# A change to a kernel

A Trainium2 kernel in Tile for eight cores. Each change is traced through the code before it is run; then its result is given, and at the end why.

## The inputs

From the reference program:

~~~python
D_MODEL = 1024
BATCH = 1
SEQ = 2048
DEPTH = 1
GRID_W = 64
D_MIX = 1024
EPS = 1e-6
HG_HEADS = 4
HG_DK = 128
HG_DV = 128
HG_KW = HG_HEADS * HG_DK
HG_VW = HG_HEADS * HG_DV
CHUNK = 64
ATT_HEADS = 8
ATT_KV_HEADS = 2
ATT_DH = 64
ATT_GROUP = ATT_HEADS // ATT_KV_HEADS
ATT_QW = ATT_HEADS * ATT_DH
ATT_KVW = ATT_KV_HEADS * ATT_DH
ROPE_THETA = 10000.0
Q_BLOCK = 128
D_IN = 2 * HG_KW + HG_KW + 2 * HG_VW + ATT_QW + 2 * ATT_KVW
D_FF = -(-8 * D_MODEL // (3 * 256)) * 256
kernel_name = "hybrid_hgrn2_axial_gqa_encoder"
_drawn_inputs = setup_float32
def setup_float32(seed: int = 0) -> dict:
    key = jax.random.key(0)
    ks = jax.random.split(key, 16)
    f32 = jnp.float32
    gain = lambda k, shape: 1.0 + 0.02 * jax.random.normal(k, shape, f32)
    return {
        "x": jax.random.normal(ks[0], (BATCH, SEQ, D_MODEL), f32),
        "norm1_w": gain(ks[1], (DEPTH, D_MODEL)),
        "w_in": jax.random.normal(ks[2], (DEPTH, D_MODEL, D_IN), f32) * D_MODEL ** -0.5,
        "lb_logits": 0.5 * jax.random.normal(ks[3], (2, DEPTH + 1, HG_KW), f32),
        "hg_norm_w": gain(ks[4], (DEPTH, HG_DV)),
        "q_norm_w": gain(ks[5], (DEPTH, ATT_DH)),
        "k_norm_w": gain(ks[6], (DEPTH, ATT_DH)),
        "att_norm_w": gain(ks[7], (DEPTH, ATT_QW)),
        "w_out": jax.random.normal(ks[8], (DEPTH, D_MIX, D_MODEL), f32) * D_MIX ** -0.5,
        "norm2_w": gain(ks[9], (DEPTH, D_MODEL)),
        "w_gate_up": jax.random.normal(ks[10], (DEPTH, D_MODEL, 2 * D_FF), f32) * D_MODEL ** -0.5,
        "w_down": jax.random.normal(ks[11], (DEPTH, D_FF, D_MODEL), f32) * D_FF ** -0.5,
        "final_norm_w": gain(ks[12], (D_MODEL,)),
    }
def setup_float32(seed=0):
    import zlib
    import numpy as np
    out = dict(_drawn_inputs(seed))
    spreads = {}
    factors = {'lb_logits': 3.491,
     'hg_norm_w': 7.853,
     'q_norm_w': 4.456,
     'k_norm_w': 4.398,
     'att_norm_w': 4.717,
     'norm2_w': 4.733,
     'final_norm_w': 2.893}
    for name, (base, spread) in spreads.items():
        noise = np.random.default_rng([zlib.crc32(name.encode()), seed]).standard_normal(out[name].shape)
        drawn = base * np.exp(spread * noise) if base else spread * noise
        out[name] = jnp.asarray(drawn.astype(out[name].dtype))
    for name, factor in factors.items():
        out[name] = (out[name] * factor).astype(out[name].dtype)
    return out
def setup_inputs():
    return {k: jnp.asarray(v).astype(jnp.bfloat16) for k, v in setup_float32(0).items()}
~~~

## The kernel

This version passes the check below. Parts that the changes do not touch are left out, as marked.

~~~python
import numpy as np
import concourse.bass as bass
from concourse import mybir
from concourse.kernels.custom_comms.mesh import tile_mesh_allgather_device, tile_mesh_alltoall_device
ACT = mybir.ActivationFunctionType
ALU = mybir.AluOpType
AX = mybir.AxisListType
F32 = mybir.dt.float32
BF = mybir.dt.bfloat16
U8 = mybir.dt.uint8
GROUPS = [list(range(8))]
ROW = ("core_a", "core_b", "hbm")
EPS = 1e-6
def input_shard_spec():
    return {"x": (None, ROW, None)}
def _rope_table():
    t = np.arange(2048)
    freqs = 10000.0 ** (-np.arange(0, 32, 2, dtype=np.float32) / np.float32(32))
    row = (t // 64).astype(np.float32)
    col = (t % 64).astype(np.float32)
    ang = np.concatenate([row[:, None] * freqs, col[:, None] * freqs], axis=-1).astype(np.float32)
    return np.concatenate([np.cos(ang), np.sin(ang)], axis=-1).astype(np.float32)
def _masks():
    s = np.arange(128)[:, None]
    t = np.arange(128)[None, :]
    return np.concatenate([s <= t, s >= t], axis=1).astype(np.uint8)
def kernel(tc, ins, outs):
# ... lines 28 to 34 left out
    rope_dram = nc.inline_tensor(_rope_table(), name="rope_tab")
    mask_dram = nc.inline_tensor(_masks(), name="mask_tab")
    ident_dram = nc.inline_tensor(np.eye(128, dtype=np.float32).astype(mybir.dt.np(BF)) if hasattr(mybir.dt, "np") else _bf_eye(), name="ident_tab")
    pid = nc.sync.partition_id()
    V, S, G, T, D = nc.vector, nc.scalar, nc.gpsimd, nc.tensor, nc.sync
    def bc(ap, shape):
        return ap.to_broadcast(shape)
    from contextlib import ExitStack
    with ExitStack() as st:
        P = st.enter_context(tc.sbuf_pool(name="persist", bufs=1))
        W = st.enter_context(tc.sbuf_pool(name="wts", bufs=1))
        R = st.enter_context(tc.sbuf_pool(name="rot", bufs=2))
        PS = st.enter_context(tc.psum_pool(name="ps", bufs=2))
        eps_t = P.tile([128, 1], F32, name="eps_t")
        V.memset(eps_t[:], EPS)
        warm = P.tile([128, 1], F32, name="warm")
        S.activation(warm[:], eps_t[:], ACT.Tanh)
        x_sb = P.tile([128, 2, 1024], BF, name="x_sb")
        for t in range(2):
            D.dma_start(out=x_sb[:, t, :], in_=x_in[t * 128:(t + 1) * 128, :])
        n1b = P.tile([128, 1024], BF, name="n1b", tag="bw", bufs=1)
        D.dma_start(out=n1b[:], in_=ins["norm1_w"][0].partition_broadcast(128))
        ident = P.tile([128, 128], BF, name="ident")
        D.dma_start(out=ident[:], in_=ident_dram[:, :])
        prow = P.tile([64, 128], BF, name="prow")
        G.memset(prow[:], 0.0)
        S.dma_start(out=prow[0:8, :], in_=ins["norm1_w"][0].rearrange("(k p) -> k p", p=128))
        S.dma_start(out=prow[8:12, :], in_=ins["att_norm_w"][0].rearrange("(k p) -> k p", p=128))
        S.dma_start(out=prow[12:13, :], in_=ins["hg_norm_w"][:, :])
        S.dma_start(out=prow[13:21, :], in_=ins["lb_logits"][0].rearrange("l (h p) -> (l h) p", p=128))
        S.dma_start(out=prow[21:29, :], in_=ins["lb_logits"][1].rearrange("l (h p) -> (l h) p", p=128))
        D1 = dict(tag="u8", bufs=11)
        D2 = dict(tag="d2", bufs=11)
        S.dma_start(out=prow[29:37, :], in_=ins["norm2_w"][0].rearrange("(k p) -> k p", p=128))
        wkv = W.tile([128, 8, 256], BF, name="wkv", **D2)
        D.dma_start(out=wkv[:], in_=w_in[:, :, 3072:3328])
        rope = P.tile([128, 2, 64], F32, name="rope")
        D.dma_start(out=rope[:], in_=rope_dram[bass.ds(pid * 256, 256), :].rearrange("(t p) c -> p t c", p=128))
        qkw = P.tile([128, 2, 64], BF, name="qkw")
        S.dma_start(out=qkw[:, 0, :], in_=ins["q_norm_w"][0].partition_broadcast(128))
        S.dma_start(out=qkw[:, 1, :], in_=ins["k_norm_w"][0].partition_broadcast(128))
        wsec = {}
        def load_sec(name, c0):
            w = W.tile([128, 8, 512], BF, name="w_" + name, **D1)
            D.dma_start(out=w[:], in_=w_in[:, :, c0:c0 + 512])
            wsec[name] = w
        load_sec("ff", 512)
        load_sec("fb", 1024)
        load_sec("uq", 0)
        mask = P.tile([128, 2, 128], U8, name="mask")
        D.dma_start(out=mask[:], in_=mask_dram[:, :].rearrange("p (d t) -> p d t", d=2))
        load_sec("ug", 2048)
        load_sec("aq", 2560)
        load_sec("ui", 1536)
        vr = W.tile([128, 2, 1024], BF, name="vr", **D2)
        vi = vr[:, 0, :].rearrange("p (t f) -> p t f", t=2)
        rmask = vr[:, 1, :]
        mS = W.tile([128, 2, 2, 4, 128], BF, name="mS", **D2)
        ones = P.tile([128, 128], BF, name="ones")
        G.memset(ones[:], 1.0)
        nhalf = P.tile([128, 16], F32, name="nhalf")
# ... lines 96 to 99 left out
        pT_ps = PS.tile([128, 64], BF, name="pT_ps", tag="mm")
        T.transpose(pT_ps[:, 0:64], prow[0:64, :], ident[0:64, 0:64])
        pT = P.tile([128, 37], F32, name="pT")
        V.tensor_copy(out=pT[:], in_=pT_ps[:, 0:37])
        n2w = pT[:, 29:37]
        n1w = pT[:, 0:8]
        attw = pT[:, 8:12]
        hgw_half = P.tile([128, 1], F32, name="hgw_half")
        V.tensor_scalar(out=hgw_half[:], in0=pT[:, 12:13], scalar1=0.5, scalar2=None, op0=ALU.mult)
        lbv = pT[:, 13:29].rearrange("p (d l h) -> p d l h", d=2, l=2)
        lth = P.tile([128, 2, 4], F32, name="lth")
        V.tensor_tensor(out=lth[:], in0=lbv[:, :, 0, :], in1=lbv[:, :, 1, :], op=ALU.subtract)
        S.activation(lth[:], lth[:], ACT.Tanh, scale=0.5)
        Ac = P.tile([128, 2, 4], F32, name="Ac")
        Bc = P.tile([128, 2, 4], F32, name="Bc")
        nAc = P.tile([128, 2, 4], F32, name="nAc")
        V.tensor_scalar(out=Ac[:], in0=lth[:], scalar1=-0.25, scalar2=0.25, op0=ALU.mult, op1=ALU.add)
        V.tensor_scalar(out=Bc[:], in0=lth[:], scalar1=0.25, scalar2=0.75, op0=ALU.mult, op1=ALU.add)
        V.tensor_scalar(out=nAc[:], in0=lth[:], scalar1=0.25, scalar2=-0.25, op0=ALU.mult, op1=ALU.add)
        def rstd_of(dst, ss, n, inv):
            G.tensor_scalar(out=dst, in0=ss, scalar1=inv, scalar2=EPS, op0=ALU.mult, op1=ALU.add)
            G.tensor_tensor(out=dst, in0=dst, in1=nhalf[:, 0:n], op=ALU.pow)
        hT = W.tile([128, 8, 256], BF, name="hT", **D2)
        for t in range(2):
            h = R.tile([128, 1024], BF, name="h", tag="hrow")
            ss = R.tile([128, 1], F32, name="ss1", tag="ss1")
            S.activation(h[:], x_sb[:, t, :], ACT.Square, accum_out=ss[:])
            rs = R.tile([128, 1], F32, name="rs1", tag="rs1")
            rstd_of(rs[:], ss[:], 1, 1.0 / 1024)
            V.scalar_tensor_tensor(out=h[:], in0=x_sb[:, t, :], scalar=rs[:], in1=n1b[:], op0=ALU.mult, op1=ALU.mult)
            hp = PS.tile([128, 8, 128], BF, name="hp", tag="mm")
            for k in range(8):
                T.transpose(hp[:, k, :], h[:, k * 128:(k + 1) * 128], ident[:])
            V.tensor_copy(out=hT[:, 0:4, t * 128:(t + 1) * 128], in_=hp[:, 0:4])
            S.copy(out=hT[:, 4:8, t * 128:(t + 1) * 128], in_=hp[:, 4:8])
        rt = P.tile([128, 2, 2, 4, 32], F32, name="rt")
        for qk in range(2):
            wv = qkw[:, qk, :].rearrange("p (j e) -> p j e", e=2)
            for t in range(2):
                for kind, (cs, e) in enumerate([(0, 0), (1, 1), (1, 0), (0, 1)]):
                    sc = 0.125 if qk == 0 else 1.0
                    V.scalar_tensor_tensor(out=rt[:, t, qk, kind, :], in0=rope[:, t, cs * 32:cs * 32 + 32], scalar=sc,
                                           in1=wv[:, :, e], op0=ALU.mult, op1=ALU.mult)
        def rope_norm(ps_ap, nh, t, qk, dst_view):
            sqx = W.tile([128, 2, 8, 64], F32, name="sqx", **D2)
            sq = sqx[:, 0]
            S.activation(sq[:, 0:nh, :], ps_ap, ACT.Square)
            ssq = R.tile([128, 8], F32, name="ssq", tag="ssq")
            V.tensor_reduce(out=ssq[:, 0:nh], in_=sq[:, 0:nh, :], op=ALU.add, axis=AX.X)
            rq = R.tile([128, 8], F32, name="rq", tag="rq")
            rstd_of(rq[:, 0:nh], ssq[:, 0:nh], nh, 1.0 / 64)
            xn = sqx[:, 1]
            V.tensor_tensor(out=xn[:, 0:nh, :], in0=ps_ap, in1=bc(rq[:, 0:nh].unsqueeze(2), [128, nh, 64]), op=ALU.mult)
            xv = xn[:, 0:nh, :].rearrange("p h (j e) -> p h j e", e=2)
            tmp = W.tile([128, 4, 8, 32], F32, name="ropetmp", **D2)
            for kind, e in enumerate([0, 1, 0, 1]):
                eng = V if kind < 2 else G
                eng.tensor_tensor(out=tmp[:, kind, 0:nh, :], in0=xv[:, :, :, e],
                                  in1=bc(rt[:, t, qk, kind, :].unsqueeze(1), [128, nh, 32]), op=ALU.mult)
            V.tensor_tensor(out=dst_view[:, :, 0:32], in0=tmp[:, 0, 0:nh, :], in1=tmp[:, 1, 0:nh, :], op=ALU.subtract)
            G.tensor_tensor(out=dst_view[:, :, 32:64], in0=tmp[:, 2, 0:nh, :], in1=tmp[:, 3, 0:nh, :], op=ALU.add)
        kvp = P.tile([128, 772], BF, name="kvp")
        KV = P.tile([128, 8, 772], BF, name="KV")
# ... lines 163 to 165 left out
        for t in range(2):
            ps = PS.tile([128, 512], F32, name="kv_ps", tag="pv")
            for k in range(8):
                T.matmul(ps[:, 0:256], lhsT=hT[:, k, t * 128:(t + 1) * 128], rhs=wkv[:, k, :], start=(k == 0), stop=(k == 7))
            kv_ps.append(ps)
        for t in range(2):
            ps = kv_ps[t]
            S.copy(out=vview[:, t, :, 0:64], in_=ps[:, 128:256].rearrange("p (v d) -> p v d", v=2))
            kn = R.tile([128, 2, 64], F32, name="kn", tag="kn", bufs=1)
            rope_norm(ps[:, 0:128].rearrange("p (v d) -> p v d", v=2), 2, t, 1, kn[:])
            kz = R.tile([128, 2, 128], BF, name="kz", tag="kz")
            kT_ps = PS.tile([128, 2, 128], BF, name="kT_ps", tag="mm")
            for v in range(2):
                hi, lo = (slice(0, 64), slice(64, 128)) if v == 0 else (slice(64, 128), slice(0, 64))
                V.tensor_copy(out=kz[:, v, hi], in_=kn[:, v, :])
                V.tensor_tensor(out=kz[:, v, lo], in0=kn[:, v, :], in1=kz[:, v, hi], op=ALU.subtract)
                G.memset(kz[:, v, lo.start:lo.start + 1], 1.0)
                T.transpose(kT_ps[:, v, :], kz[:, v, :], ident[:])
            V.tensor_copy(out=kvp[:, 0:512].rearrange("p (v c) -> p v c", v=2)[:, :, t * 128:(t + 1) * 128], in_=kT_ps[:])
        tile_mesh_allgather_device(tc, KV[:], kvp[:], "R p f -> S p R f", replica_groups=GROUPS)
        def proj_T(name, use):
            for hh in range(2):
                ps = PS.tile([128, 2, 256], F32, name="pT_" + name, tag="st", bufs=4)
                for i in range(2):
                    h = hh * 2 + i
                    for k in range(8):
                        T.matmul(ps[:, i, :], lhsT=wsec[name][:, k, h * 128:(h + 1) * 128], rhs=hT[:, k, :],
                                 start=(k == 0), stop=(k == 7))
                use(slice(hh * 512, hh * 512 + 512), ps[:].rearrange("p h t -> p (h t)"))
        tg = W.tile([128, 2, 1024], F32, name="tg", **D1)
        gg = W.tile([128, 2, 1032], F32, name="gg", **D1)
        bb = W.tile([128, 2, 1024], F32, name="bb", **D1)
        EE = W.tile([128, 4, 1024], BF, name="EE", **D1)
        qk3 = W.tile([128, 4, 1024], BF, name="qk3", **D1)
        sv_all = EE[:].bitcast(F32).rearrange("p a f -> p (a f)").rearrange("p (a f) -> p a f", a=2)
        last = []
        G.memset(gg[:, :, 0:8], 0.0)
        def silu_of(idx):
            def use(cs, ps):
                sv = sv_all[:, idx // 3, cs]
                last.append(S.activation(sv, ps, ACT.Tanh, scale=0.5))
                V.scalar_tensor_tensor(out=qk3[:, idx, cs], in0=sv, scalar=1.0, in1=ps, op0=ALU.add, op1=ALU.mult)
            return use
        for d, name in ((0, "ff"), (1, "fb")):
            proj_T(name, lambda cs, ps: S.activation(tg[:, d, cs], ps, ACT.Tanh, scale=0.5))
        proj_T("uq", silu_of(0))
        proj_T("ug", silu_of(3))
        q_ps = []
        for t in range(2):
            ps = PS.tile([128, 512], F32, name="q_ps", tag="pv")
            for k in range(8):
                T.matmul(ps[:], lhsT=hT[:, k, t * 128:(t + 1) * 128], rhs=wsec["aq"][:, k, :], start=(k == 0), stop=(k == 7))
            q_ps.append(ps)
        for t in range(2):
            ps = PS.tile([128, 512], F32, name="i_ps", tag="mm")
            for k in range(8):
                T.matmul(ps[:], lhsT=hT[:, k, t * 128:(t + 1) * 128], rhs=wsec["ui"][:, k, :], start=(k == 0), stop=(k == 7))
            S.copy(out=vi[:, t, :], in_=ps[:])
        qz = {}
        for t in range(2):
            ps = q_ps[t]
            qn = W.tile([128, 8, 2, 64], BF, name="qn", **D2)
            rope_norm(ps[:].rearrange("p (h d) -> p h d", d=64), 8, t, 0, qn[:, :, 0, :])
            G.tensor_copy(out=qn[:, :, 1, :], in_=qn[:, :, 0, :])
            G.memset(qn[:, 0:4, 1, 0:1], 0.0)
            G.memset(qn[:, 4:8, 0, 0:1], 0.0)
            for v in range(2):
                qT_ps = PS.tile([128, 4, 128], BF, name="qT_ps", tag="mm")
                for g in range(4):
                    T.transpose(qT_ps[:, g, :], qn[:, v * 4 + g, :, :].rearrange("p v d -> p (v d)"), ident[:])
                z = P.tile([128, 4, 128], BF, name=f"qz{t}{v}")
                S.copy(out=z[:], in_=qT_ps[:])
                qz[t, v] = z
        qin = W.tile([128, 2, 1024], BF, name="qin", **D2)
        kin = W.tile([128, 2, 1024], BF, name="kin", **D2)
        qx = W.tile([128, 2, 1024], BF, name="qx", **D2)
        kE = W.tile([128, 2, 1024], BF, name="kE", **D2)
        kp = W.tile([128, 2, 1024], BF, name="kp", **D2)
        qs = W.tile([128, 2, 512], BF, name="qs", **D2)
        with tc.issue_after(last[-1].ins):
            pre = S.preload_act_table_set("natural_log_exp_and_others")
        for d in range(2):
            for h in range(4):
                hs = slice(h * 256, (h + 1) * 256)
                with tc.issue_after(pre.ins):
                    S.activation(gg[:, d, 8 + h * 256:8 + (h + 1) * 256], tg[:, d, hs], ACT.Ln,
                                 bias=Bc[:, d, h:h + 1], scale=Ac[:, d, h:h + 1])
                G.tensor_scalar(out=qk3[:, 1 + d, hs], in0=tg[:, d, hs], scalar1=nAc[:, d, h:h + 1],
                                scalar2=Ac[:, d, h:h + 1], op0=ALU.mult, op1=ALU.add)
        V.tensor_tensor_scan(out=bb[:, 0, :], data0=rmask, data1=gg[:, 0, 8:1032], initial=0.0, op0=ALU.mult, op1=ALU.add)
        V.tensor_tensor_scan(out=bb[:, 1, :], data0=gg[:, 1, 7:1031], data1=rmask, initial=0.0, op0=ALU.add, op1=ALU.mult)
        b4 = bb[:].rearrange("p d (h c t) -> p d h c t", h=4, c=4)
        g4 = gg[:, 1, 8:1032].rearrange("p (h c t) -> p h c t", h=4, c=4)
        ref = P.tile([128, 2, 4, 4], F32, name="ref")
        tot = P.tile([128, 2, 4, 4], F32, name="tot")
        dif = P.tile([128, 2, 4, 4], F32, name="dif")
        V.tensor_copy(out=ref[:, 0], in_=b4[:, 0, :, :, 31])
        V.tensor_copy(out=tot[:, 0], in_=b4[:, 0, :, :, 63])
        V.tensor_copy(out=ref[:, 1], in_=b4[:, 1, :, :, 32])
        V.tensor_tensor(out=tot[:, 1], in0=b4[:, 1, :, :, 63], in1=g4[:, :, :, 63], op=ALU.add)
        for d in range(2):
            bv = bb[:, d, :].rearrange("p (hc t) -> p hc t", t=64)
# ... lines 268 to 270 left out
        V.tensor_tensor(out=dif[:], in0=tot[:], in1=ref[:], op=ALU.subtract)
        sca = P.tile([128, 2, 2, 4, 4], F32, name="sca")
        scb = P.tile([128, 2, 4, 6], F32, name="scb")
        V.memset(scb[:], 0.0)
        pairs = P.tile([128, 2, 4, 4], F32, name="pairs")
        G.memset(pairs[:], 0.0)
        for d in range(2):
# ... lines 278 to 284 left out
            V.tensor_copy(out=kEl[:, :, :, se], in_=lr[:, :, :, se])
            V.tensor_tensor(out=pairs[:, d].rearrange("p h (t i) -> p h t i", i=2)[:, :, :, fi], in0=lr[:, :, :, fi], in1=br[:, :, :, se], op=ALU.add)
            V.tensor_copy(out=qxl[:, :, :, fi], in_=br[:, :, :, fi])
            V.tensor_tensor(out=qxl[:, :, :, se], in0=br[:, :, :, se], in1=to[:, :, :, fi], op=ALU.add)
            V.tensor_copy(out=scb[:, d, :, 2:4], in_=qxl[:, :, t2, :])
            V.tensor_reduce(out=scb[:, d, :, 4:5], in_=to[:, :, t2, :], op=ALU.add, axis=AX.X)
            V.tensor_reduce(out=scb[:, d, :, 5:6], in_=to[:, :, 1 - t2, :], op=ALU.add, axis=AX.X)
            V.tensor_tensor(out=qxl[:, :, t2, :], in0=qxl[:, :, t2, :], in1=bc(scb[:, d, :, 5:6], [128, 4, 2]), op=ALU.add)
            V.tensor_tensor(out=scb[:, d, :, 5:6], in0=scb[:, d, :, 4:5], in1=scb[:, d, :, 5:6], op=ALU.add)
        S.activation(sca[:], sca[:], ACT.Exp)
        S.activation(scb[:], scb[:], ACT.Exp)
        S.activation(pairs[:], pairs[:], ACT.Exp)
        def ck(ap):
            return ap.rearrange("p (hc t) -> p hc t", t=64)
        def per_chunk(ap):
            return bc(ap.rearrange("p h c -> p (h c)").unsqueeze(2), [128, 16, 64])
        kT = W.tile([128, 2, 2, 4, 128], BF, name="kT", **D2)
        for d in range(2):
            S.activation(EE[:, 2 * d, :], bb[:, d, :], ACT.Exp, scale=(1.0 if d == 0 else -1.0))
            V.tensor_tensor(out=kin[:, d, :], in0=qk3[:, 1 + d, :], in1=EE[:, 2 * d + 1, :], op=ALU.mult)
            V.tensor_tensor(out=ck(kE[:, d, :]), in0=ck(kin[:, d, :]), in1=per_chunk(sca[:, 0, d]), op=ALU.mult)
            for t in range(2):
                ps = PS.tile([128, 4, 128], BF, name="kinT", tag="pv")
                for h in range(4):
                    T.transpose(ps[:, h, :], kE[:, d, h * 256 + t * 128:h * 256 + (t + 1) * 128], ident[:])
                S.copy(out=kT[:, d, t], in_=ps[:])
        T0b = W.tile([128, 2, 4, 128], BF, name="T0b", **D2)
        snd = W.tile([128, 8, 66], F32, name="snd", **D2)
        rcx = W.tile([128, 10, 66], F32, name="rcx", **D2)
        snd4 = snd[:].bitcast(BF)[:, :, 0:128].rearrange("p (h f) (d v) -> p d h f v", f=2, d=2)
        sndd = snd[:, :, 64:66].rearrange("p (h f) d -> p d h f", f=2)
        for d in range(2):
            ct = []
            for t in (d, 1 - d):
                ps = PS.tile([128, 4, 128], F32, name="ctr", tag="pv")
                for h in range(4):
                    T.matmul(ps[:, h, :], lhsT=kT[:, d, t, h, :], rhs=vi[:, t, h * 128:(h + 1) * 128],
                             start=(h == 0), stop=True, skip_group_check=True)
                ct.append(ps)
            S.copy(out=T0b[:, d], in_=ct[0][:])
            cs = R.tile([128, 4, 128], F32, name="cs", tag="cs", bufs=1)
# ... lines 326 to 330 left out
        for d in range(2):
# ... lines 332 to 338 left out
            for t in range(2):
                ps = PS.tile([128, 4, 128], F32, name="sc_ps", tag="pv")
# ... lines 341 to 345 left out
        oS = W.tile([128, 1024], F32, name="oS", **D2)
        for hp_ in range(2):
            oT = PS.tile([128, 2, 256], F32, name="oT", tag="pv")
# ... lines 349 to 364 left out
        def pass1(t):
            mx = R.tile([128, 2, 4, 4], F32, name="mx", tag="mx")
            for g in range(4):
                for j in range(4):
                    for v in range(2):
                        s1 = PS.tile([128, 512], F32, name="s1", tag="st", bufs=4)
                        T.matmul(s1[:], lhsT=qz[t, v][:, g, :], rhs=KV[:, 2 * j:2 * j + 2, v * 256:v * 256 + 256], start=True, stop=True)
                        V.tensor_reduce(out=mx[:, v, g, j:j + 1], in_=s1[:], op=ALU.max, axis=AX.X)
                    yield
            nm = R.tile([128, 2, 4], BF, name="nm", tag="nm")
            V.tensor_reduce(out=nm[:], in_=mx[:], op=ALU.max, axis=AX.X, negate=True)
            nms[t] = nm
        def pass2(t):
            nm = nms[t]
            for v in range(2):
                mp = PS.tile([128, 4, 128], F32, name="mp", tag="pv" if t == 0 else "mm")
                for g in range(4):
                    T.matmul(mp[:, g, :], lhsT=bc(nm[:, v, g:g + 1], [128, 128]), rhs=ident[:], start=True, stop=True)
                r = 64 if v == 0 else 0
                S.copy(out=qz[t, v][r:r + 1, :, :], in_=mp[r:r + 1, :, :])
            pv = [PS.tile([128, 4, 65], F32, name="pv", tag="pv") for v in range(2)]
            pvs[t] = pv
            pts = {}
            def scores(kt):
                s, hh = kt // 2, kt % 2
                for v in range(2):
                    sp = PS.tile([128, 512], F32, name="sT", tag="st", bufs=4)
                    T.matmul(sp[:], lhsT=KV[:, s, v * 256 + hh * 128:v * 256 + (hh + 1) * 128],
                             rhs=qz[t, v][:].rearrange("p g q -> p (g q)"), start=True, stop=True)
                    pt = R.tile([128, 4, 128], BF, name="pt", tag="pt", bufs=6)
                    S.activation(pt[:].rearrange("p g q -> p (g q)"), sp[:], ACT.Exp)
                    pts[kt, v] = pt
            def values(kt):
                s, hh = kt // 2, kt % 2
                for v in range(2):
                    for g in range(4):
                        T.matmul(pv[v][:, g, :], lhsT=pts[kt, v][:, g, :],
                                 rhs=KV[:, s, 512 + hh * 130 + v * 65:512 + hh * 130 + (v + 1) * 65],
                                 start=(kt == 0 and g == 0), stop=(kt == 15), skip_group_check=True)
            scores(0)
            yield
            for kt in range(1, 16):
                scores(kt)
                yield
                values(kt - 1)
            values(15)
        def att_out(t):
            pv = pvs[t]
            rl = R.tile([128, 2, 4, 1], F32, name="rl", tag="rl")
            o = R.tile([128, 2, 4, 64], F32, name="oatt", tag="ra", bufs=1)
            for v in range(2):
                V.reciprocal(out=rl[:, v], in_=pv[v][:, :, 64:65])
                V.tensor_tensor(out=o[:, v], in0=pv[v][:, :, 0:64], in1=bc(rl[:, v], [128, 4, 64]), op=ALU.mult)
            of = o[:].rearrange("p v g d -> p (v g d)")
            jk = R.tile([128, 512], BF, name="jk", tag="jb")
            ss = R.tile([128, 1], F32, name="ssa", tag="ssa")
            S.activation(jk[:], of, ACT.Square, accum_out=ss[:])
            rs = R.tile([128, 1], F32, name="rsa", tag="rsa")
            rstd_of(rs[:], ss[:], 1, 1.0 / 512)
            ob = R.tile([128, 512], BF, name="ob", tag="ob")
            V.tensor_scalar(out=ob[:], in0=of, scalar1=rs[:], scalar2=None, op0=ALU.mult)
            ps = PS.tile([128, 4, 128], BF, name="oTp", tag="mm" if t == 0 else "pv")
            for j in range(4):
                T.transpose(ps[:, j, :], ob[:, j * 128:(j + 1) * 128], ident[:])
            V.tensor_tensor(out=mixT[:, t, 4:8, :], in0=ps[:], in1=bc(attw.unsqueeze(2), [128, 4, 128]), op=ALU.mult)
        def run(*streams):
            live = list(streams)
            while live:
                for g in list(live):
                    if next(g, live) is live:
                        live.remove(g)
        p1 = pass1(0)
        for _ in range(6):
            next(p1)
        rcb = rcx[:].bitcast(BF)
        stb = W.tile([128, 8, 2, 64], BF, name="stb", **D2)
        st32 = W.tile([128, 2, 8, 64], F32, name="st32", **D2)
        EG = mybir.EngineType
        man = ExitStack()
        man.enter_context(tc.manual_schedule(engines={EG.DVE, EG.PE, EG.Activation}))
        if True:
            V.memset(st32[:, 0, 0, :], 0.0)
            V.memset(st32[:, 1, 7, :], 0.0)
            for i in range(7):
                r = 7 - i
                V.scalar_tensor_tensor(out=st32[:, 0, i + 1, :], in0=st32[:, 0, i, :], scalar=rcx[:, i + 1, 64:65],
                                       in1=rcb[:, i + 1, 0:64], op0=ALU.mult, op1=ALU.add)
                V.scalar_tensor_tensor(out=st32[:, 1, r - 1, :], in0=st32[:, 1, r, :], scalar=rcx[:, r + 1, 65:66],
                                       in1=rcb[:, r + 1, 64:128], op0=ALU.mult, op1=ALU.add)
            V.tensor_copy(out=stb[:], in_=st32[:].rearrange("p d r v -> p r d v"))
        Sst = W.tile([128, 8, 2, 64], BF, name="Sst", **D2)
# ... lines 456 to 458 left out
        Sv = W.tile([128, 2, 4, 128], BF, name="Sv", **D2)
        mixT = P.tile([128, 2, 8, 128], BF, name="mixT")
        oF = W.tile([128, 1024], F32, name="oF", **D2)
        osq = W.tile([128, 1024], BF, name="osq", **D2)
        rn = W.tile([128, 1024], F32, name="rn", **D2)
        hgw_q = P.tile([128, 1], F32, name="hgw_q")
        V.tensor_scalar(out=hgw_q[:], in0=hgw_half[:], scalar1=0.5, scalar2=None, op0=ALU.mult)
        def hg_out():
            V.tensor_copy(out=Sv[:, 0].rearrange("p h (f v) -> p h f v", f=2),
                          in_=Sst[:, :, 0, :].rearrange("p (h f) v -> p h f v", f=2))
            G.tensor_copy(out=Sv[:, 1].rearrange("p h (f v) -> p h f v", f=2),
                          in_=Sst[:, :, 1, :].rearrange("p (h f) v -> p h f v", f=2))
            yield
            cs2 = [slice(0, 512), slice(512, 1024)]
            oX = [PS.tile([128, 2, 256], F32, name="oX", tag="mm") for _ in range(2)]
            for hp_ in range(2):
                for i in range(2):
                    h = hp_ * 2 + i
                    for d in range(2):
                        T.matmul(oX[hp_][:, i, :], lhsT=Sv[:, d, h], rhs=qx[:, d, h * 256:(h + 1) * 256], start=(d == 0), stop=(d == 1))
                V.tensor_tensor(out=oF[:, cs2[hp_]], in0=oX[hp_][:].rearrange("p h t -> p (h t)"), in1=oS[:, cs2[hp_]], op=ALU.add)
                S.activation(osq[:, cs2[hp_]], oF[:, cs2[hp_]], ACT.Square, scale=0.5)
                yield
            nrm = [PS.tile([128, 512], F32, name="nrm", tag="mm") for _ in range(2)]
            for hp_ in range(2):
                T.matmul(nrm[hp_][:], lhsT=ones[:], rhs=osq[:, cs2[hp_]], start=True, stop=True)
                S.activation(rn[:, cs2[hp_]], nrm[hp_][:], ACT.Ln, scale=1.0 / 128, bias=eps_t[:])
                S.activation(rn[:, cs2[hp_]], rn[:, cs2[hp_]], ACT.Exp, scale=-0.5)
                yield
            for hp_ in range(2):
                V.scalar_tensor_tensor(out=oF[:, cs2[hp_]], in0=oF[:, cs2[hp_]], scalar=hgw_q[:], in1=rn[:, cs2[hp_]], op0=ALU.mult, op1=ALU.mult)
                V.tensor_tensor(out=mixT[:, :, 2 * hp_:2 * hp_ + 2, :].rearrange("p t h s -> p h t s"),
                                in0=oF[:, cs2[hp_]].rearrange("p (h t s) -> p h t s", h=2, t=2),
                                in1=qk3[:, 3, cs2[hp_]].rearrange("p (h t s) -> p h t s", h=2, t=2), op=ALU.mult)
                yield
        fnw = P.tile([128, 1024], BF, name="fnw", tag="bw", bufs=1)
        D.dma_start(out=fnw[:], in_=ins["final_norm_w"][:].partition_broadcast(128))
        wo = []
        for half in range(2):
            w = W.tile([128, 8, 512], BF, name="wo", **D1)
# ... lines 499 to 501 left out
        def load_gu(c):
            w = W.tile([128, 8, 2, 256], BF, name="gu", **D1)
            for j in range(2):
                D.dma_start(out=w[:, :, j, :], in_=w_gu[:, :, j * 2816 + c * 256:j * 2816 + (c + 1) * 256])
            gu[c] = w
# ... lines 507 to 510 left out
        def outproj(t):
            x1t = P.tile([128, 1024], F32, name=f"x1_{t}")
            x1[t] = x1t
            for half in range(2):
                ps = PS.tile([128, 512], F32, name="op", tag="mm")
                for k in range(8):
                    T.matmul(ps[:], lhsT=mixT[:, t, k, :], rhs=wo[half][:, k, :], start=(k == 0), stop=(k == 7))
                V.tensor_tensor(out=x1t[:, half * 512:(half + 1) * 512], in0=ps[:], in1=x_sb[:, t, half * 512:(half + 1) * 512], op=ALU.add)
            h = R.tile([128, 1024], BF, name="h2", tag="hrow")
            ss = R.tile([128, 1], F32, name="ss2", tag="ss1")
            S.activation(h[:], x1t[:], ACT.Square, accum_out=ss[:])
            rs = R.tile([128, 1], F32, name="rs2", tag="rs1")
            rstd_of(rs[:], ss[:], 1, 1.0 / 1024)
            V.tensor_scalar(out=h[:], in0=x1t[:], scalar1=rs[:], scalar2=None, op0=ALU.mult)
            hp = PS.tile([128, 8, 128], BF, name="h2p", tag="mm")
            for k in range(8):
                T.transpose(hp[:, k, :], h[:, k * 128:(k + 1) * 128], ident[:])
            h2 = P.tile([128, 8, 128], BF, name=f"h2T_{t}")
            V.tensor_tensor(out=h2[:], in0=hp[:], in1=bc(n2w.unsqueeze(2), [128, 8, 128]), op=ALU.mult)
            h2T[t] = h2
        acts = {}
        fall = {}
        def gate_up(t):
            act = R.tile([128, 22, 128], BF, name="act", tag="act", bufs=1)
            for c in (range(11) if t == 0 else [2, 3, 4, 5, 6, 7, 8, 9, 10, 0, 1]):
                ps = PS.tile([128, 2, 2, 128], F32, name="gu_ps", tag="mm")
                for j in range(2):
                    for f in range(2):
                        for k in range(8):
                            T.matmul(ps[:, j, f, :], lhsT=gu[c][:, k, j, f * 128:(f + 1) * 128], rhs=h2T[t][:, k, :],
                                     start=(k == 0), stop=(k == 7))
                th = R.tile([128, 2, 128], F32, name="th", tag="th")
                S.activation(th[:], ps[:, 0], ACT.Tanh, scale=0.5)
                sg = R.tile([128, 2, 128], F32, name="sg", tag="sg")
                V.scalar_tensor_tensor(out=sg[:], in0=th[:], scalar=1.0, in1=ps[:, 0], op0=ALU.add, op1=ALU.mult)
                V.tensor_tensor(out=act[:, 2 * c:2 * c + 2, :], in0=sg[:], in1=ps[:, 1], op=ALU.mult)
            acts[t] = act
        def down(t):
            act = acts[t]
            x2 = x1[t]
            ss2 = R.tile([128, 2], F32, name="ssf", tag="ssf")
            for half in range(2):
                ps = PS.tile([128, 512], F32, name="dn_ps", tag="mm")
                for f in range(22):
                    T.matmul(ps[:], lhsT=act[:, f, :], rhs=dn[f // 2][:, f % 2, half * 512:(half + 1) * 512],
                             start=(f == 0), stop=(f == 21))
                hs = slice(half * 512, (half + 1) * 512)
                V.scalar_tensor_tensor(out=x2[:, hs], in0=ps[:], scalar=0.5, in1=x1[t][:, hs], op0=ALU.mult, op1=ALU.add)
                junk = R.tile([128, 512], BF, name="junk3", tag="jb")
                S.activation(junk[:], x2[:, hs], ACT.Square, accum_out=ss2[:, half:half + 1])
            fin = R.tile([128, 1024], BF, name="fin", tag="hrow")
            fall[t] = [W.tile([128, 8, 512], BF, name="fall", **D1) for _ in range(2)]
            ss = R.tile([128, 1], F32, name="ss3", tag="ss1")
            V.tensor_tensor(out=ss[:], in0=ss2[:, 0:1], in1=ss2[:, 1:2], op=ALU.add)
            rs = R.tile([128, 1], F32, name="rs3", tag="rs1")
            rstd_of(rs[:], ss[:], 1, 1.0 / 1024)
            ov = out.rearrange("(r t p) f -> t p r f", t=2, p=128)
            with tc.collective(replica_groups=GROUPS, shared_outs=[f[:] for f in fall[t]], sems=2) as cc:
                for half in range(2):
                    hs = slice(half * 512, (half + 1) * 512)
                    V.scalar_tensor_tensor(out=fin[:, hs], in0=x2[:, hs], scalar=rs[:], in1=fnw[:, hs], op0=ALU.mult, op1=ALU.mult)
                    cc.remote_dma_broadcast_einops(fall[t][half][:], fin[:, hs], remote_sem=cc.sems[half], repeat="R p f -> S p R f")
                for half in range(2):
                    cc.wait_inc(cc.sems[half], 16, acquire=[fall[t][half][:]])
            for half in range(2):
                hs = slice(half * 512, (half + 1) * 512)
                D.dma_start(out=ov[t][:, :, hs], in_=fall[t][half][:])
        run(p1)
        p2 = pass2(0)
        p1 = pass1(1)
        for _ in range(2):
            next(p2)
            next(p1)
        run(hg_out(), p2, p1)
        man.close()
        dn = []
        for c in range(11):
            w = W.tile([128, 2, 1024], BF, name="dn", **D2)
            D.dma_start(out=w[:], in_=w_dn[:, 2 * c:2 * c + 2, :])
            dn.append(w)
        p2 = pass2(1)
        next(p2)
        att_out(0)
        outproj(0)
        run(p2)
# ... lines 596 to 599 left out
        load_gu(0)
        load_gu(1)
        gate_up(1)
        down(1)
def _bf_eye():
    import ml_dtypes
    return np.eye(128).astype(ml_dtypes.bfloat16)
~~~

## The check

Each version is built for the chip and then run in the instruction-level simulator with its race detector on. The run must end, and the outputs must be finite and agree with the reference within bounds. A version can fail by a data race, a semaphore race, a deadlock, NaN or inf, wrong values, a read of memory that it has not written, or a refusal by the build. The simulator fills memory that was never written with NaN and refuses most reads of bytes that still belong to an earlier tile. Tile gives a tile its slot at its first write; tiles of one tag take their slots in the order in which the code first writes them, while other ready work may be reordered; a deadlock over slots is found when the kernel is built.

## Change 1, to the kernel above

~~~diff
--- before.py
+++ after.py
@@ -58,34 +58,32 @@
         D.dma_start(out=ident[:], in_=ident_dram[:, :])
         prow = P.tile([64, 128], BF, name="prow")
         G.memset(prow[:], 0.0)
-        S.dma_start(out=prow[0:8, :], in_=ins["norm1_w"][0].rearrange("(k p) -> k p", p=128))
-        S.dma_start(out=prow[8:12, :], in_=ins["att_norm_w"][0].rearrange("(k p) -> k p", p=128))
-        S.dma_start(out=prow[12:13, :], in_=ins["hg_norm_w"][:, :])
-        S.dma_start(out=prow[13:21, :], in_=ins["lb_logits"][0].rearrange("l (h p) -> (l h) p", p=128))
-        S.dma_start(out=prow[21:29, :], in_=ins["lb_logits"][1].rearrange("l (h p) -> (l h) p", p=128))
         D1 = dict(tag="u8", bufs=11)
         D2 = dict(tag="d2", bufs=11)
-        S.dma_start(out=prow[29:37, :], in_=ins["norm2_w"][0].rearrange("(k p) -> k p", p=128))
         wkv = W.tile([128, 8, 256], BF, name="wkv", **D2)
         D.dma_start(out=wkv[:], in_=w_in[:, :, 3072:3328])
-        rope = P.tile([128, 2, 64], F32, name="rope")
-        D.dma_start(out=rope[:], in_=rope_dram[bass.ds(pid * 256, 256), :].rearrange("(t p) c -> p t c", p=128))
-        qkw = P.tile([128, 2, 64], BF, name="qkw")
-        S.dma_start(out=qkw[:, 0, :], in_=ins["q_norm_w"][0].partition_broadcast(128))
-        S.dma_start(out=qkw[:, 1, :], in_=ins["k_norm_w"][0].partition_broadcast(128))
         wsec = {}
         def load_sec(name, c0):
             w = W.tile([128, 8, 512], BF, name="w_" + name, **D1)
             D.dma_start(out=w[:], in_=w_in[:, :, c0:c0 + 512])
             wsec[name] = w
         load_sec("ff", 512)
+        qkw = P.tile([128, 2, 64], BF, name="qkw")
+        D.dma_start(out=qkw[:, 0, :], in_=ins["q_norm_w"][0].partition_broadcast(128))
+        D.dma_start(out=qkw[:, 1, :], in_=ins["k_norm_w"][0].partition_broadcast(128))
+        rope = P.tile([128, 2, 64], F32, name="rope")
+        D.dma_start(out=rope[:], in_=rope_dram[bass.ds(pid * 256, 256), :].rearrange("(t p) c -> p t c", p=128))
         load_sec("fb", 1024)
+        D.dma_start(out=prow[13:29, :], in_=ins["lb_logits"].rearrange("d l (h p) -> (d l h) p", p=128))
+        D.dma_start(out=prow[8:12, :], in_=ins["att_norm_w"][0].rearrange("(k p) -> k p", p=128))
+        D.dma_start(out=prow[12:13, :], in_=ins["hg_norm_w"][:, :])
+        D.dma_start(out=prow[29:37, :], in_=ins["norm2_w"][0].rearrange("(k p) -> k p", p=128))
+        load_sec("aq", 2560)
         load_sec("uq", 0)
+        load_sec("ug", 2048)
+        load_sec("ui", 1536)
         mask = P.tile([128, 2, 128], U8, name="mask")
         D.dma_start(out=mask[:], in_=mask_dram[:, :].rearrange("p (d t) -> p d t", d=2))
-        load_sec("ug", 2048)
-        load_sec("aq", 2560)
-        load_sec("ui", 1536)
         vr = W.tile([128, 2, 1024], BF, name="vr", **D2)
         vi = vr[:, 0, :].rearrange("p (t f) -> p t f", t=2)
         rmask = vr[:, 1, :]
@@ -97,25 +95,6 @@
         G.memset(mS[:], 0.0)
         G.memset(rmask, 1.0)
         G.memset(rmask.rearrange("p (c t) -> p c t", t=64)[:, :, 0:1], 0.0)
-        pT_ps = PS.tile([128, 64], BF, name="pT_ps", tag="mm")
-        T.transpose(pT_ps[:, 0:64], prow[0:64, :], ident[0:64, 0:64])
-        pT = P.tile([128, 37], F32, name="pT")
-        V.tensor_copy(out=pT[:], in_=pT_ps[:, 0:37])
-        n2w = pT[:, 29:37]
-        n1w = pT[:, 0:8]
-        attw = pT[:, 8:12]
-        hgw_half = P.tile([128, 1], F32, name="hgw_half")
-        V.tensor_scalar(out=hgw_half[:], in0=pT[:, 12:13], scalar1=0.5, scalar2=None, op0=ALU.mult)
-        lbv = pT[:, 13:29].rearrange("p (d l h) -> p d l h", d=2, l=2)
-        lth = P.tile([128, 2, 4], F32, name="lth")
-        V.tensor_tensor(out=lth[:], in0=lbv[:, :, 0, :], in1=lbv[:, :, 1, :], op=ALU.subtract)
-        S.activation(lth[:], lth[:], ACT.Tanh, scale=0.5)
-        Ac = P.tile([128, 2, 4], F32, name="Ac")
-        Bc = P.tile([128, 2, 4], F32, name="Bc")
-        nAc = P.tile([128, 2, 4], F32, name="nAc")
-        V.tensor_scalar(out=Ac[:], in0=lth[:], scalar1=-0.25, scalar2=0.25, op0=ALU.mult, op1=ALU.add)
-        V.tensor_scalar(out=Bc[:], in0=lth[:], scalar1=0.25, scalar2=0.75, op0=ALU.mult, op1=ALU.add)
-        V.tensor_scalar(out=nAc[:], in0=lth[:], scalar1=0.25, scalar2=-0.25, op0=ALU.mult, op1=ALU.add)
         def rstd_of(dst, ss, n, inv):
             G.tensor_scalar(out=dst, in0=ss, scalar1=inv, scalar2=EPS, op0=ALU.mult, op1=ALU.add)
             G.tensor_tensor(out=dst, in0=dst, in1=nhalf[:, 0:n], op=ALU.pow)
@@ -126,7 +105,8 @@
             S.activation(h[:], x_sb[:, t, :], ACT.Square, accum_out=ss[:])
             rs = R.tile([128, 1], F32, name="rs1", tag="rs1")
             rstd_of(rs[:], ss[:], 1, 1.0 / 1024)
-            V.scalar_tensor_tensor(out=h[:], in0=x_sb[:, t, :], scalar=rs[:], in1=n1b[:], op0=ALU.mult, op1=ALU.mult)
+            for hf in (slice(0, 512), slice(512, 1024)):
+                V.scalar_tensor_tensor(out=h[:, hf], in0=x_sb[:, t, hf], scalar=rs[:], in1=n1b[:, hf], op0=ALU.mult, op1=ALU.mult)
             hp = PS.tile([128, 8, 128], BF, name="hp", tag="mm")
             for k in range(8):
                 T.transpose(hp[:, k, :], h[:, k * 128:(k + 1) * 128], ident[:])
@@ -168,6 +148,35 @@
             for k in range(8):
                 T.matmul(ps[:, 0:256], lhsT=hT[:, k, t * 128:(t + 1) * 128], rhs=wkv[:, k, :], start=(k == 0), stop=(k == 7))
             kv_ps.append(ps)
+        def proj_T(name, use):
+            for hh in range(2):
+                ps = PS.tile([128, 2, 256], F32, name="pT_" + name, tag="st", bufs=4)
+                for i in range(2):
+                    h = hh * 2 + i
+                    for k in range(8):
+                        T.matmul(ps[:, i, :], lhsT=wsec[name][:, k, h * 128:(h + 1) * 128], rhs=hT[:, k, :],
+                                 start=(k == 0), stop=(k == 7))
+                use(slice(hh * 512, hh * 512 + 512), ps[:].rearrange("p h t -> p (h t)"))
+        tg = W.tile([128, 2, 1024], F32, name="tg", **D1)
+        gg = W.tile([128, 2, 1032], F32, name="gg", **D1)
+        bb = W.tile([128, 2, 1024], F32, name="bb", **D1)
+        EE = W.tile([128, 4, 1024], BF, name="EE", **D1)
+        qk3 = W.tile([128, 4, 1024], BF, name="qk3", **D1)
+        G.memset(gg[:, :, 0:8], 0.0)
+        def silu_of(idx):
+            svt = W.tile([128, 1024], F32, name="sv", **D2)
+            def use(cs, ps):
+                sv = svt[:, cs]
+                with tc.issue_after(lns[-1].ins):
+                    S.activation(sv, ps, ACT.Tanh, scale=0.5)
+                V.scalar_tensor_tensor(out=qk3[:, idx, cs], in0=sv, scalar=1.0, in1=ps, op0=ALU.add, op1=ALU.mult)
+            return use
+        last = []
+        def gate_of(d):
+            def use(cs, ps):
+                last.append(S.activation(tg[:, d, cs], ps, ACT.Tanh, scale=0.5))
+            return use
+        proj_T("ff", gate_of(0))
         for t in range(2):
             ps = kv_ps[t]
             S.copy(out=vview[:, t, :, 0:64], in_=ps[:, 128:256].rearrange("p (v d) -> p v d", v=2))
@@ -183,75 +192,46 @@
                 T.transpose(kT_ps[:, v, :], kz[:, v, :], ident[:])
             V.tensor_copy(out=kvp[:, 0:512].rearrange("p (v c) -> p v c", v=2)[:, :, t * 128:(t + 1) * 128], in_=kT_ps[:])
         tile_mesh_allgather_device(tc, KV[:], kvp[:], "R p f -> S p R f", replica_groups=GROUPS)
-        def proj_T(name, use):
-            for hh in range(2):
-                ps = PS.tile([128, 2, 256], F32, name="pT_" + name, tag="st", bufs=4)
-                for i in range(2):
-                    h = hh * 2 + i
-                    for k in range(8):
-                        T.matmul(ps[:, i, :], lhsT=wsec[name][:, k, h * 128:(h + 1) * 128], rhs=hT[:, k, :],
-                                 start=(k == 0), stop=(k == 7))
-                use(slice(hh * 512, hh * 512 + 512), ps[:].rearrange("p h t -> p (h t)"))
-        tg = W.tile([128, 2, 1024], F32, name="tg", **D1)
-        gg = W.tile([128, 2, 1032], F32, name="gg", **D1)
-        bb = W.tile([128, 2, 1024], F32, name="bb", **D1)
-        EE = W.tile([128, 4, 1024], BF, name="EE", **D1)
-        qk3 = W.tile([128, 4, 1024], BF, name="qk3", **D1)
-        sv_all = EE[:].bitcast(F32).rearrange("p a f -> p (a f)").rearrange("p (a f) -> p a f", a=2)
-        last = []
-        G.memset(gg[:, :, 0:8], 0.0)
-        def silu_of(idx):
-            def use(cs, ps):
-                sv = sv_all[:, idx // 3, cs]
-                last.append(S.activation(sv, ps, ACT.Tanh, scale=0.5))
-                V.scalar_tensor_tensor(out=qk3[:, idx, cs], in0=sv, scalar=1.0, in1=ps, op0=ALU.add, op1=ALU.mult)
-            return use
-        for d, name in ((0, "ff"), (1, "fb")):
-            proj_T(name, lambda cs, ps: S.activation(tg[:, d, cs], ps, ACT.Tanh, scale=0.5))
-        proj_T("uq", silu_of(0))
-        proj_T("ug", silu_of(3))
+        proj_T("fb", gate_of(1))
+        pT_ps = PS.tile([128, 64], BF, name="pT_ps", tag="mm")
+        T.transpose(pT_ps[:, 0:64], prow[0:64, :], ident[0:64, 0:64])
+        pT = P.tile([128, 37], F32, name="pT")
+        V.tensor_copy(out=pT[:], in_=pT_ps[:, 0:37])
+        n2w = pT[:, 29:37]
+        attw = pT[:, 8:12]
+        hgw_half = P.tile([128, 1], F32, name="hgw_half")
+        V.tensor_scalar(out=hgw_half[:], in0=pT[:, 12:13], scalar1=0.5, scalar2=None, op0=ALU.mult)
+        lbv = pT[:, 13:29].rearrange("p (d l h) -> p d l h", d=2, l=2)
+        lth = P.tile([128, 2, 4], F32, name="lth")
+        V.tensor_tensor(out=lth[:], in0=lbv[:, :, 0, :], in1=lbv[:, :, 1, :], op=ALU.subtract)
+        S.activation(lth[:], lth[:], ACT.Tanh, scale=0.5)
+        Ac = P.tile([128, 2, 4], F32, name="Ac")
+        Bc = P.tile([128, 2, 4], F32, name="Bc")
+        nAc = P.tile([128, 2, 4], F32, name="nAc")
+        V.tensor_scalar(out=Ac[:], in0=lth[:], scalar1=-0.25, scalar2=0.25, op0=ALU.mult, op1=ALU.add)
+        V.tensor_scalar(out=Bc[:], in0=lth[:], scalar1=0.25, scalar2=0.75, op0=ALU.mult, op1=ALU.add)
+        V.tensor_scalar(out=nAc[:], in0=lth[:], scalar1=0.25, scalar2=-0.25, op0=ALU.mult, op1=ALU.add)
+        lns = []
+        for d in range(2):
+            for h in range(4):
+                hs = slice(h * 256, (h + 1) * 256)
+                with tc.issue_after(last[-1].ins):
+                    lns.append(S.activation(gg[:, d, 8 + h * 256:8 + (h + 1) * 256], tg[:, d, hs], ACT.Ln,
+                                            bias=Bc[:, d, h:h + 1], scale=Ac[:, d, h:h + 1]))
+                G.tensor_scalar(out=qk3[:, 1 + d, hs], in0=tg[:, d, hs], scalar1=nAc[:, d, h:h + 1],
+                                scalar2=Ac[:, d, h:h + 1], op0=ALU.mult, op1=ALU.add)
         q_ps = []
         for t in range(2):
-            ps = PS.tile([128, 512], F32, name="q_ps", tag="pv")
+            ps = PS.tile([128, 512], F32, name="q_ps", tag="mm")
             for k in range(8):
                 T.matmul(ps[:], lhsT=hT[:, k, t * 128:(t + 1) * 128], rhs=wsec["aq"][:, k, :], start=(k == 0), stop=(k == 7))
             q_ps.append(ps)
-        for t in range(2):
-            ps = PS.tile([128, 512], F32, name="i_ps", tag="mm")
-            for k in range(8):
-                T.matmul(ps[:], lhsT=hT[:, k, t * 128:(t + 1) * 128], rhs=wsec["ui"][:, k, :], start=(k == 0), stop=(k == 7))
-            S.copy(out=vi[:, t, :], in_=ps[:])
-        qz = {}
-        for t in range(2):
-            ps = q_ps[t]
-            qn = W.tile([128, 8, 2, 64], BF, name="qn", **D2)
-            rope_norm(ps[:].rearrange("p (h d) -> p h d", d=64), 8, t, 0, qn[:, :, 0, :])
-            G.tensor_copy(out=qn[:, :, 1, :], in_=qn[:, :, 0, :])
-            G.memset(qn[:, 0:4, 1, 0:1], 0.0)
-            G.memset(qn[:, 4:8, 0, 0:1], 0.0)
-            for v in range(2):
-                qT_ps = PS.tile([128, 4, 128], BF, name="qT_ps", tag="mm")
-                for g in range(4):
-                    T.transpose(qT_ps[:, g, :], qn[:, v * 4 + g, :, :].rearrange("p v d -> p (v d)"), ident[:])
-                z = P.tile([128, 4, 128], BF, name=f"qz{t}{v}")
-                S.copy(out=z[:], in_=qT_ps[:])
-                qz[t, v] = z
         qin = W.tile([128, 2, 1024], BF, name="qin", **D2)
         kin = W.tile([128, 2, 1024], BF, name="kin", **D2)
         qx = W.tile([128, 2, 1024], BF, name="qx", **D2)
         kE = W.tile([128, 2, 1024], BF, name="kE", **D2)
         kp = W.tile([128, 2, 1024], BF, name="kp", **D2)
         qs = W.tile([128, 2, 512], BF, name="qs", **D2)
-        with tc.issue_after(last[-1].ins):
-            pre = S.preload_act_table_set("natural_log_exp_and_others")
-        for d in range(2):
-            for h in range(4):
-                hs = slice(h * 256, (h + 1) * 256)
-                with tc.issue_after(pre.ins):
-                    S.activation(gg[:, d, 8 + h * 256:8 + (h + 1) * 256], tg[:, d, hs], ACT.Ln,
-                                 bias=Bc[:, d, h:h + 1], scale=Ac[:, d, h:h + 1])
-                G.tensor_scalar(out=qk3[:, 1 + d, hs], in0=tg[:, d, hs], scalar1=nAc[:, d, h:h + 1],
-                                scalar2=Ac[:, d, h:h + 1], op0=ALU.mult, op1=ALU.add)
         V.tensor_tensor_scan(out=bb[:, 0, :], data0=rmask, data1=gg[:, 0, 8:1032], initial=0.0, op0=ALU.mult, op1=ALU.add)
         V.tensor_tensor_scan(out=bb[:, 1, :], data0=gg[:, 1, 7:1031], data1=rmask, initial=0.0, op0=ALU.add, op1=ALU.mult)
         b4 = bb[:].rearrange("p d (h c t) -> p d h c t", h=4, c=4)
@@ -294,6 +274,13 @@
         S.activation(sca[:], sca[:], ACT.Exp)
         S.activation(scb[:], scb[:], ACT.Exp)
         S.activation(pairs[:], pairs[:], ACT.Exp)
+        proj_T("uq", silu_of(0))
+        proj_T("ug", silu_of(3))
+        for t in range(2):
+            ps = PS.tile([128, 512], F32, name="i_ps", tag="pv")
+            for k in range(8):
+                T.matmul(ps[:], lhsT=hT[:, k, t * 128:(t + 1) * 128], rhs=wsec["ui"][:, k, :], start=(k == 0), stop=(k == 7))
+            S.copy(out=vi[:, t, :], in_=ps[:])
         def ck(ap):
             return ap.rearrange("p (hc t) -> p hc t", t=64)
         def per_chunk(ap):
@@ -308,6 +295,21 @@
                 for h in range(4):
                     T.transpose(ps[:, h, :], kE[:, d, h * 256 + t * 128:h * 256 + (t + 1) * 128], ident[:])
                 S.copy(out=kT[:, d, t], in_=ps[:])
+        qz = {}
+        for t in range(2):
+            ps = q_ps[t]
+            qn = W.tile([128, 8, 2, 64], BF, name="qn", **D2)
+            rope_norm(ps[:].rearrange("p (h d) -> p h d", d=64), 8, t, 0, qn[:, :, 0, :])
+            G.tensor_copy(out=qn[:, :, 1, :], in_=qn[:, :, 0, :])
+            G.memset(qn[:, 0:4, 1, 0:1], 0.0)
+            G.memset(qn[:, 4:8, 0, 0:1], 0.0)
+            for v in range(2):
+                qT_ps = PS.tile([128, 4, 128], BF, name="qT_ps", tag="mm")
+                for g in range(4):
+                    T.transpose(qT_ps[:, g, :], qn[:, v * 4 + g, :, :].rearrange("p v d -> p (v d)"), ident[:])
+                z = P.tile([128, 4, 128], BF, name=f"qz{t}{v}")
+                S.copy(out=z[:], in_=qT_ps[:])
+                qz[t, v] = z
         T0b = W.tile([128, 2, 4, 128], BF, name="T0b", **D2)
         snd = W.tile([128, 8, 66], F32, name="snd", **D2)
         rcx = W.tile([128, 10, 66], F32, name="rcx", **D2)
@@ -442,6 +444,7 @@
         EG = mybir.EngineType
         man = ExitStack()
         man.enter_context(tc.manual_schedule(engines={EG.DVE, EG.PE, EG.Activation}))
+        S.preload_act_table_set("natural_log_exp_and_others")
         if True:
             V.memset(st32[:, 0, 0, :], 0.0)
             V.memset(st32[:, 1, 7, :], 0.0)
@@ -508,6 +511,7 @@
             load_gu(c)
         x1 = {}
         h2T = {}
+        h2rows = {}
         def outproj(t):
             x1t = P.tile([128, 1024], F32, name=f"x1_{t}")
             x1[t] = x1t
@@ -522,6 +526,9 @@
             rs = R.tile([128, 1], F32, name="rs2", tag="rs1")
             rstd_of(rs[:], ss[:], 1, 1.0 / 1024)
             V.tensor_scalar(out=h[:], in0=x1t[:], scalar1=rs[:], scalar2=None, op0=ALU.mult)
+            h2rows[t] = h
+        def h2_T(t):
+            h = h2rows[t]
             hp = PS.tile([128, 8, 128], BF, name="h2p", tag="mm")
             for k in range(8):
                 T.transpose(hp[:, k, :], h[:, k * 128:(k + 1) * 128], ident[:])
@@ -575,28 +582,29 @@
             for half in range(2):
                 hs = slice(half * 512, (half + 1) * 512)
                 D.dma_start(out=ov[t][:, :, hs], in_=fall[t][half][:])
-        run(p1)
-        p2 = pass2(0)
+        for _ in range(4):
+            next(p1)
+        run(hg_out(), p1)
         p1 = pass1(1)
-        for _ in range(2):
-            next(p2)
-            next(p1)
-        run(hg_out(), p2, p1)
+        for i, _ in enumerate(pass2(0)):
+            if i % 4 != 3:
+                next(p1)
         man.close()
         dn = []
         for c in range(11):
             w = W.tile([128, 2, 1024], BF, name="dn", **D2)
             D.dma_start(out=w[:], in_=w_dn[:, 2 * c:2 * c + 2, :])
             dn.append(w)
-        p2 = pass2(1)
-        next(p2)
         att_out(0)
         outproj(0)
-        run(p2)
+        h2_T(0)
+        run(p1)
+        run(pass2(1))
         att_out(1)
         gate_up(0)
         outproj(1)
         down(0)
+        h2_T(1)
         load_gu(0)
         load_gu(1)
         gate_up(1)
~~~

### Trace

1. The hunks, in order.
 - Loads: the `norm1_w` rows of `prow` are dropped. The two `lb_logits` loads become one. Small loads move to the SP queue. `rope`, `qkw`, `mask` and the `w_*` loads change place.
 - Parameters: the `pT_ps` block (tag "mm") moves to after the `fb` projection, and `n1w` is gone.
 - Norm 1: one row multiply becomes two halves.
 - Projections: `proj_T`, `tg`, `gg`, `bb`, `EE` and `qk3` move up, and `ff` runs before the k rope. The silu scratch moves from an alias of `EE` to new "d2" tiles `svt`.
 - Gates: `fb`, then the eight Ln, with `issue_after(last[-1].ins)`. The early preload is removed. `q_ps` goes from "pv" to "mm".
 - `uq`, `ug` and `ui` move after the Exps; `i_ps` goes from "mm" to "pv".
 - The `qz` block moves after `kT`.
 - Tail: a preload is added in the manual region, `outproj` is split by `h2_T`, and the generators are driven in another order.

2. `prow`. `G.memset(prow[:], 0.0)` covers all 64 rows. The loads then write 13:29, 8:12, 12:13 and 29:37, so rows 0:8 hold zero, not NaN. The only printed reader of `pT[:, 0:8]` was `n1w`, which no printed line uses; norm 1 uses `n1b`. `lb_logits` is (2, 2, 512), and `"d l (h p) -> (d l h) p"` gives 2·2·4 = 16 rows with strides 1024, 512 and 128, one uniform step of 128. Row 13 + 8d + 4l + h is where `lbv` with `d=2, l=2` looks. Closed.

3. Names. Does anything read a name before it is bound? `silu_of.use` reads `lns` when it is called, from `proj_T("uq", ...)`, and `lns = []` with eight appends comes before that. `last` is bound before `gate_of`, and `last[-1]` at the Ln is the second `fb` Tanh. `attw`, `hgw_half` and `n2w` are bound before `att_out`, `hgw_q` and `h2_T`. `mixT` is bound before `hg_out` runs. Closed.

4. `issue_after` edges. Ln goes after the last gate Tanh, and silu Tanh after the last Ln. The Ln needs `Bc` and `Ac`, which come from `lth`, `pT` and the `prow` loads. None of these needs a silu result. All edges point backward in code, so no cycle closes. Removing the preload leaves the Ln without a hand-placed table load. The Trainium skill says in its ScalarE page that a back-end pass puts a load before every activation that needs one, and the opening Tanh on `warm` never had one either. Alternating Tanh and Ln costs switches only.

5. Tag "mm", two slots. The order is hp, hp, kT_ps, kT_ps, pT_ps, q_ps0, q_ps1, qT_ps and so on. `q_ps0` and `q_ps1` now fill both slots until `rope_norm` reads them. Does a tile between them need "mm"? `i_ps` and `kinT` are "pv", and the silu projections are "st". At t=0, `rope_norm` reads `q_ps[0]` by Square and by the `xn` multiply, which frees a slot. `qT_ps` for v=0 takes it and is freed by `S.copy(out=z[:], ...)`; v=1 can follow in that slot. Should v=1 instead be tied to the slot of `q_ps[1]`, that one is freed by `rope_norm` at t=1, whose reads need no `qT_ps`. No cycle either way.

6. Tag "pv". kv_ps ×2 are freed by the V copy and the k rope. i_ps ×2 are freed by the copies into `vi`, and kinT by the copies into `kT`. These waits run forward. Tag "st" has four slots: ff 2, fb 2, then uq and ug reuse what the gate Tanhs release. All banks stay 2 + 2 + 4 = 8.

7. Tag "u8", eleven slots. Six `w_*` tiles plus tg, gg, bb, EE and qk3 make 11, all granted without a release. `wo` and `gu` come after and take slots of spent weights. `w_uq`, `w_ug` and `w_ui` are held longer, but their projections need no "u8" tile beyond the eleven.

8. Tag "d2", eleven slots, `svt` at 1024·4 = 4096 bytes, the size of `vr`. By first write: wkv, vr, mS, hT, four rope tiles, svt ×2, kin, kE, kT, (sqx, ropetmp, qn) ×2, T0b and on. When `svt` starts, vr, mS and hT are live, and two svt make 5. `hT` is freed by the `ui` matmuls. In the q rope vr, mS, kin, kE and kT plus 6 give 11 even with both t held. Some first writes of qin, qx, kp and qs lie in left-out lines. Even if all six of that family were live early, vr, mS and hT make 9 and two svt make 11. In the q rope `sqx` is freed once `ropetmp` is filled, so `qn` has a slot. No deadlock appears.

9. `EE` and `qk3`. `svt` replaces the alias, so EE planes are no longer overwritten by Tanh. The silu runs after the Exps of `sca`, `scb` and `pairs`, in code. Who writes `qk3[:, 0]` and `qk3[:, 3]` before their reads? `silu_of(0)` and `silu_of(3)` do; index 3 is read in `hg_out`. `kin` reads `1 + d`, filled by the GpSimd affine. The write of `EE[:, 2*d+1]` and the read of `qk3[:, 0]` lie in left-out lines; the printed code between `lns` and the silu shows no such read. `vi` shares a tile with `rmask` in a different half, and is written before the `ctr` matmuls read it.

10. Operands. `q_ps` in "mm" is still [128, 512] F32, one bank. `scalar_tensor_tensor` with `in0=sv` in SBUF and `in1=ps` in PSUM has one PSUM tensor. The GpSimd instructions moved touch `tg`, `qk3`, `qn` and other tiles, all SBUF. The halved norm 1 covers 0:512 and 512:1024, so `h` is complete before the transposes.

11. Generators. `pass1` yields 4·4 = 16 times. `p1` for t=0: 6 before the region, 4 inside it, then `run(hg_out(), p1)` takes 6 more and the finishing call that sets `nms[0]`. `hg_out` yields 1 + 2 + 2 + 2 = 7 and then ends. `pass2(0)` begins after that. It yields 1 + 15 = 16; indices 3, 7, 11 and 15 are skipped, so `next(p1)` runs 12 times, below 16, and no StopIteration arises. The iterator then finishes `values(15)` before `man.close()`. `run(p1)` later takes 4 steps and sets `nms[1]` before `run(pass2(1))`.

12. Manual order. Program order on PE, DVE and ACT must not wait on itself. `mp` for t=0 takes "pv" after `oT`; the two `mp` are freed by `S.copy`, and `pv[0]` and `pv[1]` are first written in `values(0)`, after those copies. "st" alternates sT and s1: each s1 is reduced by DVE right after its matmul, each sT by Exp, and no reader is placed behind a later tile of the tag. `oX` before `nrm`: both `oX` are read by the adds before `nrm` is written. Closed.

13. Tail. `pass2(1)` now follows `att_out(0)`, which reads and frees the t=0 `pv` pair that the t=1 pair needs. `qz[1, v]` row r is overwritten after the last `pass1(1)` matmul, in code order, and Tile tracks it. For "hrow", two slots: h2 of t=1 stays from `outproj(1)` to `h2_T(1)`, while `fin` of `down(0)` takes the slot h2 of t=0 left at `h2_T(0)`. Then `fin` of t=1 finds the other. `act` (bufs=1): `down(0)` reads it before `gate_up(1)` writes. `h2T[1]` is set before `gate_up(1)`. The `wo` pair is freed by `outproj(1)` before `fall[0]`, as the call order keeps.

14. Weighing. No read before write, cycle or illegal operand follows from the printed lines. The riskiest change is holding both "mm" slots with `q_ps` across the silu and kT work; it is closed by `i_ps` being moved to `tag="pv"` and by `S.copy(out=z[:], in_=qT_ps[:])` freeing the slot for the next `qT_ps`. What remains is the left-out lines that touch `EE`, `qin` and `qx`. The forecast is a pass.

Verdict before the run: it passes the check (chance of passing: 82 in 100).

### Result

The version passed the check.

## Why change 1 passed

A near version deadlocked:

~~~text
concourse.bass_interp.DeadlockException: Deadlock detected!
Tile kinT_572 (needed by I-573, InstMatmult from kernel.py::296) is waiting for a slot of tag 'pv' of pool 'ps' (bufs=2); all of that tag's slots are held by q_ps_404, q_ps_413.
Tile gu_883 (needed by I-884, InstDMACopy from kernel.py::508) is waiting for a slot of tag 'u8' of pool 'wts' (bufs=11); all of that tag's slots are held by EE_235, gu_862, gu_865, gu_868, gu_871, gu_874, gu_877, gu_880, qk3_236, wo_858, wo_860.
If the tiles on a line above must be live at the same time, raise bufs= for their tag or give some of them another tag.
[cut]
~~~

From that version to this one:

~~~diff
--- before.py
+++ after.py
@@ -223,5 +223,5 @@
         q_ps = []
         for t in range(2):
-            ps = PS.tile([128, 512], F32, name="q_ps", tag="pv")
+            ps = PS.tile([128, 512], F32, name="q_ps", tag="mm")
             for k in range(8):
                 T.matmul(ps[:], lhsT=hT[:, k, t * 128:(t + 1) * 128], rhs=wsec["aq"][:, k, :], start=(k == 0), stop=(k == 7))
@@ -278,5 +278,5 @@
         proj_T("ug", silu_of(3))
         for t in range(2):
-            ps = PS.tile([128, 512], F32, name="i_ps", tag="mm")
+            ps = PS.tile([128, 512], F32, name="i_ps", tag="pv")
             for k in range(8):
                 T.matmul(ps[:], lhsT=hT[:, k, t * 128:(t + 1) * 128], rhs=wsec["ui"][:, k, :], start=(k == 0), stop=(k == 7))
~~~

The place that could break most easily is the pair of `q_ps` tiles. They are written by the `aq` matmuls and, once the `qz` block is moved below the `kT` loop, read only there by `rope_norm`. In `mm` or `pv`, tags of two slots each, they hold both slots through all the code between.

In that stretch stand `i_ps` and the four `kinT` tiles. Here `q_ps` has `tag="mm"`, while `i_ps` and `kinT` have `tag="pv"`, so the `pv` slots are released by `S.copy(out=vi[:, t, :], in_=ps[:])` and `S.copy(out=kT[:, d, t], in_=ps[:])`. The next printed `mm` tile is `qT_ps`, which needs a slot only after `rope_norm` has read a `q_ps`.

The near version had `q_ps` in `pv` and `i_ps` in `mm`. Its message says `kinT_572` waits for a `pv` slot, both held by `q_ps_404` and `q_ps_413`. The release stands behind the wait. Both reads of a `q_ps` in `rope_norm`, the Square and the `xn` multiply, write `sqx`, a `d2` tile. Tiles of one tag are first written in code order, and `kT`, also `d2`, is first written before this `sqx`, by a copy that reads a `kinT`. So the reads wait for `kT`, `kT` waits for `kinT`, and `kinT` waits for the slots that the reads would free. The `gu_883` line is likely a consequence, `EE` and `qk3` never being released.

The original kernel had `q_ps` in `pv` too, but read it before any `kinT`.

On a chip. No chip run of this version is shown, and a pass in the simulator leaves that open.

The trace in hindsight. The forecast was right. Step 5 decided it: it asked what needs `mm` between the `q_ps` writes and `rope_norm`, and named `i_ps` and `kinT` as `pv`.

Step 8's count "In the q rope vr, mS, kin, kE and kT plus 6 give 11" holds only if `qin`, `qx`, `kp` and `qs` are not yet first written there. A tile has no slot before its first write, and those writes are not printed, so the printed code neither proves nor refutes the count. Its order "wkv, vr, mS, hT" is false: the first diff's context has `G.memset(mS[:], 0.0)` ahead of the `rmask` writes into `vr`, though nothing turns on it. The passing run settles that no slot deadlock occurs.

Step 9's remark on `EE` and `qk3` likewise leaned on unseen lines; the run shows no race or wrong value there.

To carry over. When a block that reads PSUM tiles is moved later, list every tile of the same tag first written between the producing matmuls and the moved reads; if the tiles fill all slots of the tag, give them a tag that nothing in between needs, and check too what other slots the reads wait for.
